# A change to a kernel

A Trainium2 kernel in raw Bass. Each change is traced through the code before it is run; then its result is given, and at the end why.

## The inputs

From the reference program:

~~~python
D_MODEL = 1024
BATCH = 1
SEQ = 256
DEPTH = 2
HEAD_DIM = 64
GLA_WIDTH = D_MODEL // 4
GLA_HEADS = GLA_WIDTH // HEAD_DIM
GLA_GATE_RANK = 16
GLA_GATE_TAU = 16.0
GLA_CHUNK = 16
SSD_WIDTH = D_MODEL // 2
SSD_HEADS = SSD_WIDTH // HEAD_DIM
SSD_GROUPS = 2
SSD_HEADS_PER_GROUP = SSD_HEADS // SSD_GROUPS
SSD_STATE = 64
SSD_CONV = 4
SSD_CHUNK = 64
SSD_XBC = SSD_WIDTH + 2 * SSD_GROUPS * SSD_STATE
RWKV_WIDTH = D_MODEL // 4
RWKV_HEADS = RWKV_WIDTH // HEAD_DIM
RWKV_DECAY_RANK = 64
RWKV_A_RANK = 64
RWKV_GATE_RANK = 128
RWKV_GN_EPS = 64e-5
MIX_WIDTH = GLA_WIDTH + SSD_WIDTH + RWKV_WIDTH
GLA_SPLITS = (GLA_WIDTH, GLA_WIDTH, GLA_WIDTH, GLA_WIDTH, GLA_GATE_RANK)
SSD_SPLITS = (SSD_WIDTH, SSD_XBC, SSD_HEADS)
RWKV_SPLITS = (RWKV_WIDTH, RWKV_WIDTH, RWKV_WIDTH, RWKV_DECAY_RANK, RWKV_A_RANK, RWKV_GATE_RANK)
GLA_COLS = sum(GLA_SPLITS)
SSD_COLS = sum(SSD_SPLITS)
RWKV_COLS = sum(RWKV_SPLITS)
N_IN = GLA_COLS + SSD_COLS + RWKV_COLS
N_EXPERTS = 16
TOP_K = 2
~~~

The reference program's inputs, by name, type and shape:

~~~text
x: float32 [1, 256, 1024]
w_in: float32 [2, 1024, 3352]
gla_w_alpha: float32 [2, 16, 256]
gla_b_alpha: float32 [2, 256]
gla_norm_g: float32 [2, 64]
ssd_conv_w: float32 [2, 4, 768]
ssd_conv_b: float32 [2, 768]
ssd_dt_bias: float32 [2, 8]
ssd_A_log: float32 [2, 8]
ssd_D: float32 [2, 8]
ssd_norm_g: float32 [2, 512]
rwkv_mu: float32 [2, 1024]
rwkv_w0: float32 [2, 256]
rwkv_w2: float32 [2, 64, 256]
rwkv_a0: float32 [2, 256]
rwkv_a2: float32 [2, 64, 256]
rwkv_g2: float32 [2, 128, 256]
rwkv_k_k: float32 [2, 256]
rwkv_k_a: float32 [2, 256]
rwkv_r_k: float32 [2, 4, 64]
rwkv_ln_g: float32 [2, 256]
rwkv_ln_b: float32 [2, 256]
w_out: float32 [2, 1024, 1024]
ln1_g: float32 [2, 1024]
ln1_b: float32 [2, 1024]
router_w: float32 [1024, 16]
router_b: float32 [16]
exp_w_gate: float32 [2, 16, 1024, 512]
exp_w_up: float32 [2, 16, 1024, 512]
exp_w_down: float32 [2, 16, 512, 1024]
ln2_g: float32 [2, 1024]
ln2_b: float32 [2, 1024]
~~~

## The kernel

This version passes the check below. Parts that the changes do not touch are left out, as marked.

~~~python
from contextlib import ExitStack
import concourse.bass as bass
import numpy as np
from concourse import mybir
ALU = mybir.AluOpType
ACT = mybir.ActivationFunctionType
AX = mybir.AxisListType
F32 = mybir.dt.float32
P = 128
HALF = 64
def hybrid_trunk(nc: bass.Bass, t: dict, out: bass.AP):
    L, D, N_IN = t["w_in"].shape
    S = t["x"].shape[1]
    TT = S // P
    KD = D // P
    NE = t["exp_w_gate"].shape[1]
# ... lines 17 to 29 left out
    EPG = NE // NG
# ... lines 31 to 44 left out
    SL = 64
    HS = SL // TT
    ROUNDS = S // SL
    GU = 8
    GG = 4
# ... lines 50 to 66 left out
    def expert_loads(l):
# ... lines 68 to 71 left out
        def down(e):
            src = t["exp_w_down"][l, e].rearrange("(p b) n -> p b n", b=FB)
            for h in range(2):
                yield f"down{e}", h, [(src[:, 2 * h:2 * h + 2, :], None)]
        yield from gate_up(0, 0)
        for e in range(NE):
            if e + 1 < NE:
                yield from gate_up(e, 1)
                yield from gate_up(e + 1, 0)
            if e + 2 == NE:
                yield from gate_up(e + 1, 1)
            yield from down(e)
# ... lines 84 to 96 left out
    slot_of, before, landed = [], [], []
    seen, holds, at = [0] * (NSLOT + MORE + ONCE), [None] * (NSLOT + MORE + ONCE), 0
    for n, (l, name, h, parts) in enumerate(loads):
# ... lines 100 to 103 left out
        elif (name, h) == ("rw0", 0):
            cycle, at = list(range(NSLOT)), min(range(0, NSLOT, 2), key=lambda b: holds[b]) if l else 0
        slot = cycle[at]
        at = (at + 1) % len(cycle)
# ... lines 108 to 114 left out
    with ExitStack() as ctx:
        def sb(name, shape, dt=F32):
            return ctx.enter_context(nc.sbuf_tensor(name, shape, dt))
        class Signal:
            def __init__(self, name, per=1):
                self.sem, self.per, self.given = ctx.enter_context(nc.semaphore(name)), per, 0
            def __call__(self, l, n=None):
                return self.sem, l * self.per + (self.per if n is None else n)
# ... lines 123 to 130 left out
        bank = [ctx.enter_context(nc.psum_tensor(f"bank{i}", [P, 512], F32)) for i in range(8)]
# ... lines 132 to 151 left out
        rout_w = sb("rout_w", [P, KD, NE])
        rout_b = sb("rout_b", [P, NE])
# ... lines 154 to 162 left out
        rt = sb("rt", [P, 6, TT, NE])
        rg = sb("rg", [P, 4, TT, NG])
        gate = sb("gate", [P, TT, NE])
# ... lines 166 to 169 left out
        sel_b = sb("sel_b", [P, TT, NE], mybir.dt.bfloat16)
        rout_pad = sb("rout_pad", [P, KD, 2 * NE])
        quarters = sb("quarters", [P, 2 * NE])
# ... lines 173 to 175 left out
        slot_col = sb("slot_col", [P, ROUNDS])
        ident_b = sb("ident_b", [P, P], mybir.dt.bfloat16)
        g_col = sb("g_col", [P, 2, GU])
        pos = sb("pos", [P, TT, NE])
# ... lines 180 to 232 left out
        mixers.close()
        ring_more = sb("ring_more", [P, MORE, 4, BCOL])
        ln2_rows = ring_more[:, 0].rearrange("p k n -> p (k n)").rearrange("p (a d) -> p a d", a=2)
        xg = sb("xg", [P, 3, GG, KD, SL])
        once = sb("once", [P, 4, BCOL])
# ... lines 238 to 244 stand in the diff
        slot_full = [ctx.enter_context(nc.semaphore(f"slot_full{i}")) for i in range(NSLOT + MORE)]
        rows_loaded = ctx.enter_context(nc.semaphore("rows_loaded"))
        slot_full += [rows_loaded] * ONCE
        x_moved = ctx.enter_context(nc.semaphore("x_moved"))
        small_loaded = ctx.enter_context(nc.semaphore("small_loaded"))
        out_ready = ctx.enter_context(nc.semaphore("out_ready"))
        ln_loaded = Signal("ln_loaded", 32)
        gn_loaded = Signal("gn_loaded", 32)
        masks_done = ctx.enter_context(nc.semaphore("masks_done"))
        s_small = ctx.enter_context(nc.semaphore("s_small"))
        rows_zero = ctx.enter_context(nc.semaphore("rows_zero"))
        pool_step = ctx.enter_context(nc.semaphore("pool_step"))
# ... lines 257 to 264 stand in the diff
                t_q=1, t_carry=1, t_srw=3, t_yrw=1, t_glaz=2, t_ssd_tm=3, t_edge=1, t_cb=1, t_seg=4, t_yssd=3,
                t_sssd=1, t_gkt=1, t_gsc=1, t_sgla=1, t_ygla=1, t_cat=4, t_mix=4, t_quarter=2, t_route=1, t_slots=1, t_first=KD, t_wgu=2 * NE, t_wd=2 * NE,
                t_pos=1, t_hid_more=NE * (ROUNDS - 1), t_y_more=NE * (ROUNDS - 1),
                v_proj=8, v_gates=2, v_ssmax=1, v_decay=1, v_ratio=1, v_bonus=1, v_kcm=1, v_bcm=1, v_rcm=1,
                v_pair=4, v_inv0=2, v_lvl=10, v_inv=10, v_q=1, v_carry=1, v_srw=3, v_gz=1, v_gcum=1, v_gqk=1,
# ... lines 270 to 275 left out
                s_edge=2, s_xs=3, s_rssd=2, s_gnr=1, s_rgla=1, s_cat=8, s_rstd=5, s_expl=1, s_pos=1).items():
            SIG[name] = Signal(name, per)
        for name, per in STEPS.items():
            SIG[name] = Signal(name, int(per * ROUNDS * NE))
        def done(name, l, n=None):
            assert n is None or 1 <= n <= SIG[name].per
            return SIG[name](l, n)
# ... lines 283 to 290 left out
        def last_use(l, name, h):
            kind = name.rstrip("0123456789")
            e = int(name[len(kind):] or 0)
            n = {"rw": 2 * e + 2, "xbc": 2 * e + 6, "qk": 10, "vg": 12, "z": 14, "out": e + 3,
                 "gate": 2 * e + h + 1, "up": 2 * e + h + 1, "down": 2 * e + h + 1}[kind]
            return {"out": "t_mix", "gate": "t_wgu", "up": "t_wgu", "down": "t_wd"}.get(kind, "t_proj"), l, n
# ... lines 297 to 301 left out
        def tile_(j):
            return slice(P * j, P * j + P)
# ... lines 304 to 311 left out
        def each(ap, n):
            return ap.unsqueeze(1).to_broadcast([P, n, ap.shape[-1]])
        def wide(ap, n):
            return ap.unsqueeze(2).to_broadcast([P, ap.shape[1], n])
        V, A, T, G = nc.vector, nc.scalar, nc.tensor, nc.gpsimd
# ... lines 317 to 325 left out
        CROWD = HS + 0.5
        b_hid, b_turn, b_y = (bank[4], bank[5]), bank[6], bank[7]
# ... lines 328 to 340 left out
        def units_in(g, rounds):
            return GU if rounds == 1 and g == 2 else GG
        def gather(g, k, out_, next_tile=None, units=GG):
            at, width = GG * (g % 2) * HS, units * HS
            for j in range(TT):
                if next_tile and j:
                    next_tile()
                for c in range(2):
                    cols = slice(KD * HALF * c + k, KD * HALF * (c + 1), KD)
                    m = T.matmul(out_[half(c), width * j:width * j + width], x_tm[:, j, cols], pick[:, j, at:at + width],
                                 start=True, stop=True)
            return m
        def steps_of(n, rounds):
            i = n % GG
            if n // GG + 1 == NE * rounds // GG:
                return (), ()
            if rounds > 1:
                return (), tuple(range(KD)) if i == GG - 1 else ()
            if n < GG:
                return (2 * i, 2 * i + 1), ()
            return ((2 * i,), (2 * i + 1,)) if n < GU else ((), ())
        first_bank = (7, 6, 5, 7, 6, 5, 6, 5)
        def first_out(k):
            return side_cols(bank[first_bank[k]], 0)
        def first_before(k):
            return max([i + 1 for i in range(k) if first_bank[i] == first_bank[k]], default=0)
        def side_cols(b, i):
            return b[:, GG * SL * i:GG * SL * i + GG * SL]
        def gates_at(n, rounds):
            return n + GU < NE * rounds + n % GU and n % GU == (GU // 2 if rounds == 1 else GU - 1)
        def gates_by(n, rounds):
            return 1 + n // GU + (gates_at(n, rounds) or n % GU > GU // 2 and rounds == 1 and n + GU < NE + n % GU)
        def pick_slots(g, rounds, tiles=range(TT)):
            per = GU // rounds
            for j in tiles:
                m = V.tensor_tensor(pick[:, j, :].rearrange("p (e s) -> p e s", e=per),
                                    slot_row[:, P * j:P * j + HS * rounds].unsqueeze(1).to_broadcast([P, per, HS * rounds]),
                                    pos[:, j, g * per:g * per + per].unsqueeze(2).to_broadcast([P, per, HS * rounds]),
                                    ALU.is_equal)
            return m
        class Steps:
            def __init__(self, l, rounds):
                self.l, self.rounds = l, rounds
            def at(self, name, n):
                return done(name, self.l, n * (ROUNDS // self.rounds))
            def mark(self, ins, name):
                return inc(ins, name, ROUNDS // self.rounds)
            def after_last(self, name, more, n):
                e, r = divmod(n, self.rounds)
# ... lines 390 to 397 left out
                if self.rounds == 1:
                    eng.sem_inc(SIG[name].sem, SIG[name].per)
        def buffer_of(g, rounds):
            if rounds > 1:
                return xg[:, 1]
# ... lines 403 to 412 stand in the diff
            return slice(SL * side_of(n, i), SL * side_of(n, i) + SL)
        def slot_w(l, name, h):
            q = index[l, name, h]
            return slot_ap(slot_of[q]), (slot_full[slot_of[q]], landed[q])
        def first_half(pe, l):
# ... lines 418 to 420 left out
            for k in range(4):
                pe.wait_ge(*done("s_first", l, k + 1))
                for i, w in enumerate((wg, wu)):
                    T.matmul(b_hid[0][half_of(0, i), :], xg[:, 1, 0, k, :], w[:, k, :], start=(k == 0), stop=False)
                if k == 1:
                    for later in range(4, KD):
                        pe.wait_ge(*done("s_first", l, first_before(later)))
                        inc(gather(0, later, first_out(later)), "t_first")
# ... lines 429 to 431 left out
        def experts_t(pe, l, rounds):
            N, st = NE * rounds, Steps(l, rounds)
            at, mark = st.at, st.mark
            def slot_gates(g):
                for u in range(0, GU, 2):
                    e = (g * GU + u) // rounds
                    for i in range(2):
                        for j in range(TT):
                            w = gate[:, j, e:e + 2] if rounds == 1 else gate[:, j, e:e + 1].to_broadcast([P, 2])
                            at_slot = SL * i + HS * j
                            m = T.matmul(b_y[at_slot:at_slot + HS, u:u + 2],
                                         pick[:, j, (u + i) * HS:(u + i) * HS + HS], w, start=True, stop=True)
                            if rounds == 1 and (g, u, i, j) == (0, 0, 0, 0):
                                inc(m, "t_wgu")
                mark(m, "t_gcol")
            def hidden(n, h):
                e, r = divmod(n, rounds)
                x = buffer_of(set_of(n, rounds), rounds)[:, n - GG * set_of(n, rounds)]
                b = b_hid[n % 2]
                if h == 0:
                    if n >= 2:
# ... lines 453 to 458 stand in the diff
                    pe.wait_ge(*at("s_xg", KD * (n // GG) + 4 * h + 4))
                ws = []
                for kind in ("gate", "up"):
                    w, full = slot_w(l, f"{kind}{e}", h)
                    pe.wait_ge(*full)
                    ws.append(w)
                for k in range(4):
                    if n == 0 and h == 1 and rounds == 1:
                        pe.wait_ge(*done("s_first", l, 4 + k + 1))
                    for i, w in enumerate(ws):
                        m = T.matmul(b[half_of(n, i), :], x[:, 4 * h + k, :], w[:, k, :],
                                     start=(h == 0 and k == 0), stop=(h == 1 and k == 3))
                if r == rounds - 1:
                    inc(m, "t_wgu")
                elif h == 1:
                    inc(m, "t_hid_more")
            def turn(n):
                pe.wait_ge(*at("v_gu", n + 1))
                if n:
                    pe.wait_ge(*at("v_he", n))
                for fb in range(FB):
                    m = T.transpose(b_turn[:, tile_(fb)], gu[:, fb::FB], ident[:])
                mark(m, "t_turn")
            def down(n, parts=(0, 1)):
                e, r = divmod(n, rounds)
# ... lines 484 to 494 stand in the diff
                    for fb in (2 * h, 2 * h + 1):
                        for hf in range(2):
                            m = T.matmul(b[SL * hf:SL * hf + SL, :], he[n % 2][:, fb, :], w[:, 2 * (fb % 2) + hf, :],
                                         start=(fb == 0), stop=(fb == FB - 1))
                    if r == rounds - 1:
                        inc(m, "t_wd")
                    elif h == 1:
# ... lines 502 to 525 stand in the diff
                pe.wait_ge(*done("s_first", l, KD))
            else:
                pe.wait_ge(*at("v_pick", 1))
                pe.wait_ge(*done("s_first", l))
                for k in range(KD):
                    if first_before(k):
                        pe.wait_ge(*at("s_xg", first_before(k)))
                    mark(gather(0, k, first_out(k)), "t_gather")
                pe.wait_ge(*at("s_xg", KD))
            pe.wait_ge(*at("v_pick", 1))
            slot_gates(0)
# ... lines 537 to 543 stand in the diff
                    hidden(n, 1)
                if 0 < n < N - 1:
# ... lines 546 to 553 stand in the diff
                if 0 < n < N - 1 and not turn_of_group:
                    hidden(n + 1, 0)
# ... lines 556 to 583 stand in the diff
                if rounds > 1 and n % GU == GU - 1 and behind:
                    pe.wait_ge(*at("s_yhi", n + 1))
                    pe.wait_ge(*at("v_ylo", n + 1))
                    slot_gates(g)
# ... lines 588 to 597 stand in the diff
            st.skip(pe, "t_y_more")
            if rounds == 1 and l < L - 1:
                keep_busy(7, 8)
        def affine_x1(out_, in_, l, k):
            return A.activation(out_.rearrange("p u (j s) -> p j u s", j=TT),
                                in_.rearrange("p (j u s) -> p j u s", u=out_.shape[1], j=TT), ACT.Identity,
                                scale=ln_cm[:, l, 0, k:k + 1], bias=ln_cm[:, l, 1, k:k + 1])
        def experts_s(act, l, rounds):
            N, st = NE * rounds, Steps(l, rounds)
            at, mark = st.at, st.mark
            def x_take(g, k, b):
                act.wait_ge(*at("t_gather", KD * g + k + 1))
                mark(affine_x1(buffer_of(g, rounds)[:, :, k, :], b, l, k), "s_xg")
            def silu(n):
                act.wait_ge(*at("t_turn", n + 1))
                if n:
                    act.wait_ge(*at("v_he", n))
                mark(A.activation(act_g, b_turn[:].rearrange("p (b a s) -> p b a s", b=FB, a=2)[:, :, side_of(n, 0)], ACT.Silu), "s_silu")
            def y_high(n):
                act.wait_ge(*st.after_last("t_wd", "t_y_more", n))
                if n:
                    act.wait_ge(*at("t_scat", n))
                mark(A.activation(y_hi[:], y_bank(n, N)[:], ACT.Copy), "s_yhi")
            if rounds == 1:
                st.have(act, "s_xg", KD)
            else:
                for k in range(KD):
                    x_take(0, k, first_out(k))
# ... lines 626 to 644 stand in the diff
            N, st = NE * rounds, Steps(l, rounds)
            at, mark = st.at, st.mark
            def picks(g):
                if g:
                    dve.wait_ge(*at("t_gather", 2 * KD * g))
                    dve.wait_ge(*at("t_gcol", g))
                elif rounds > 1:
                    dve.wait_ge(*done("t_first", l))
                if g == 0 and rounds == 1:
                    st.have(dve, "v_pick", 1)
                else:
                    mark(pick_slots(g, rounds), "v_pick")
            def gate_col(g):
                dve.wait_ge(*at("t_gcol", g + 1))
                mark(V.tensor_copy(g_col[0:SL, g % 2, 0:GU:2], b_y[0:SL, 0:GU:2]), "v_gcol")
                mark(V.tensor_copy(g_col[SL:P, g % 2, 1:GU:2], b_y[SL:P, 1:GU:2]), "v_gcol")
            def take_hidden(n):
                dve.wait_ge(*st.after_last("t_wgu", "t_hid_more", n))
                if n % GU == 0:
                    dve.wait_ge(*at("v_gcol", 2 * (n // GU) + 2))
                if n:
                    dve.wait_ge(*at("t_turn", n))
                mark(V.tensor_scalar(gu, b_hid[n % 2][:], g_col[:, n // GU % 2, n % GU:n % GU + 1], None, ALU.mult), "v_gu")
            def product(n):
                dve.wait_ge(*at("s_silu", n + 1))
                if n > 1:
                    dve.wait_ge(*st.after_last("t_wd", "t_y_more", n - 2))
                mark(V.tensor_tensor(he[n % 2], act_g, b_turn[:].rearrange("p (b a s) -> p b a s", b=FB, a=2)[:, :, side_of(n, 1)], ALU.mult),
                     "v_he")
            def y_low(n):
                dve.wait_ge(*at("s_yhi", n + 1))
# ... lines 676 to 705 stand in the diff
        da_again = sc[0][:, 0, 0:P]
        seg_left = sc[1][:, 0, 0:P]
        cum_rows = sc[1][:, 1, 0:P]
        seg_right = sc[0][:].rearrange("p b s -> p (b s)").rearrange("p (h s) -> p h s", h=4)
        def seg_w4(q):
# ... lines 711 to 731 left out
        def _(sp):
            for j in range(TT):
                sp.dma_start(x_tm[:, j, :], t["x"][0, tile_(j), :]).then_inc(x_moved, 16)
            def load_rows():
                sp.wait_ge(rows_zero, 2)
                for name, (at, per) in rows.items():
                    src = t[name]
                    if name == "gla_norm_g":
                        for h in range(2):
                            sp.dma_start(vec_rows[at:at + L, h * HD:(h + 1) * HD], src).then_inc(rows_loaded, 16)
                        continue
                    if name == "ssd_conv_w":
                        flat = src.rearrange("l k (b p) -> (l k b) p", p=P)
                    elif name == "rwkv_r_k":
# ... lines 746 to 766 left out
            for n, (l, name, h, parts) in enumerate(loads):
# ... lines 768 to 776 left out
                if before[n] is not None:
                    sp.wait_ge(*done(*last_use(*loads[before[n]][:3])))
                if slot >= NSLOT and (before[n] is None or loads[before[n]][0] < l):
                    sp.wait_ge(*done("t_cat", l))
                if n < 2:
# ... lines 782 to 784 left out
                    continue
                for src, c in parts:
                    dst = slot_ap(slot)
                    if c is None:
# ... lines 789 to 793 left out
            for n in range(2 * TT):
# ... lines 795 to 799 left out
                sp.dma_start(out[0, tile_(j), cs], x_tm[:, j, cs]).then_inc(x_moved, 16)
            sp.wait_ge(x_moved, 16 * 3 * TT)
        @block.gpsimd
        def _(pool):
# ... lines 804 to 820 left out
            for m in (ident2, head_ones, tri_incl, tri_after, tri_before, chunk_mask, level_mask, level0_tm,
                      scan_reset):
                one = 0.0 if m is level_mask else 1.0
# ... lines 824 to 830 left out
            step(G.tensor_copy(ident_b[:], ident[:]))
# ... lines 832 to 839 left out
            for q in range(4):
                step(G.tensor_copy(quarters[2 * NE * q:2 * NE * q + 2 * NE, :],
                                   ident[2 * NE * q:2 * NE * q + 2 * NE, 2 * NE * q:2 * NE * q + 2 * NE]))
# ... lines 843 to 852 left out
            for q in range(P // HS):
                step(G.iota(slot_col[HS * q:HS * q + HS, :], [[HS, ROUNDS]], base=1 + P * (q % TT), channel_multiplier=1,
# ... lines 855 to 876 left out
            step(G.tensor_copy(rout_pad[:, :, 0:NE], rout_w[:]))
# ... lines 878 to 892 left out
        def _(pe):
# ... lines 894 to 898 left out
            def residual(j, ks):
                for k in ks:
                    for hf in range(2):
                        T.matmul(bank[2 * j + hf][:].rearrange("p (c k) -> p k c", k=KD)[:, k], x_cm[:, k, tile_(j)],
                                 ident_a[:, half(hf)], start=(k == 0), stop=False, skip_group_check=True)
# ... lines 904 to 907 left out
            def turn_tile(j, banks, name):
                for k in range(KD):
                    b, i = divmod(k, KD // len(banks))
                    m = T.transpose(bank[banks[b]][:, tile_(i)], x_tm[:, j, k::KD], ident[:])
                    if i == KD // len(banks) - 1:
                        inc(m, name)
            def turn_x(l):
                for j in range(TT):
                    if l and j == 0:
                        pe.wait_ge(*done("s_rstd", l - 1, 4))
                    elif l:
                        pe.wait_ge(*done("v_z", l - 1, TT + 1))
                    turn_tile(j, x_banks[j], "t_x")
            def project(l, i, between=None):
                if i in (0, 1, 4, 7):
                    pass
                elif i < 10:
# ... lines 925 to 934 left out
                def tm(out_, j, c, n):
                    for k in range(KD):
                        if k == KD // 2 and between:
                            between()
                        m = T.matmul(out_, x_cm[:, k, tile_(j)], w[:, k, c:c + n], start=(k == 0), stop=(k == KD - 1))
# ... lines 940 to 945 left out
                elif i < 10:
# ... lines 947 to 951 left out
            for l in range(L):
# ... lines 953 to 986 left out
                for j in range(TT):
                    m = T.matmul(bank[4][:, j * RW:j * RW + RW], fac[3][:, 1, tile_(j)], g2_w[:],
# ... lines 989 to 994 left out
                def turned(dst, src):
                    for j in range(TT):
                        for b in range(2):
                            m = T.transpose(dst[:, j * RW + b * P:j * RW + b * P + P], src[:, b, tile_(j)], ident[:])
# ... lines 999 to 1009 left out
                for j in range(TT):
                    m = T.matmul(bank[4][:, P + SH * j:P + SH * j + SH], low[:, tile_(j)], dt_pick[:], start=True, stop=True)
# ... lines 1012 to 1017 left out
                for j in range(TT):
                    for b in range(2):
                        m = T.matmul(bank[4][:, j * NH + 2 * b:j * NH + 2 * b + 2], fac[0][:, b, tile_(j)],
# ... lines 1021 to 1088 left out
                for j in range(TT):
                    pe.wait_ge(*done("v_inv", l, 9 + j))
                    for h in range(NH):
                        for c in range(2):
                            m = T.matmul(bank[2 + j][half(c), tile_(h)], inv_t[half(c), j, by_row(h), :],
# ... lines 1094 to 1096 left out
                for j in range(TT):
                    for b in range(2):
                        m = T.transpose(bank[6][:, j * GW + b * P:j * GW + b * P + P], gla_k[:, b, tile_(j)], ident[:])
# ... lines 1100 to 1107 left out
                def gla_states():
# ... lines 1109 to 1111 left out
                    for c in range(NC - 1):
                        pc, j = halves(c)
                        for h in range(NH):
                            ps, b = halves(h)
                            hs = slice(h * HD, h * HD + HD)
                            m = T.matmul(bank[sgla_bank[c]][ps, (c * 2 + b) * HD:(c * 2 + b) * HD + HD], gla_kt[pc, j, hs],
# ... lines 1118 to 1121 left out
                for j in range(TT):
                    for h in range(NH):
                        ps, b = halves(h)
                        for c in range(2):
                            m = T.matmul(bank[(4, 3)[c]][ps, col(2 * j + b)], a_w1[half(c), j, h, 0, :],
                                         gmat[half(c), j, by_row(h), 0, 1, :], start=True, stop=True)
                inc(m, "t_q")
                for c in (1, 2):
                    pc, j = halves(c)
                    for h in range(NH):
                        ps, b = halves(h)
                        m = T.matmul(bank[6][ps, (b * 2 + c - 1) * HD:(b * 2 + c) * HD], a_w1[pc, j, h, 0, :],
# ... lines 1134 to 1143 left out
                def carried(c, h):
                    ps, b = halves(h)
                    return bank[srw_bank[c]][ps, (c * 2 + b) * HD:(c * 2 + b) * HD + HD]
# ... lines 1147 to 1159 left out
                def ssd_rows(j):
                    for b in range(4):
                        m = T.transpose(bank[j][:, tile_(b)], xbc[:, b, tile_(j)], ident[:])
# ... lines 1163 to 1167 left out
                for c in (1, 2):
                    pe.wait_ge(*done("v_srw", l, c))
                    for h in range(NH):
                        ps, b = halves(h)
                        m = T.matmul(carried(c, h), tm_t[ps, b, c - 1, :], st_rw[ps, b, c, :], start=False, stop=True,
# ... lines 1173 to 1176 left out
                inc(T.transpose(bank[6][:, 0:P], xbc[:, 4, tile_(0)], ident[:]), "t_ssd_tm")
# ... lines 1178 to 1184 left out
                for g in range(2):
                    ps = slice(HALF * g, HALF * g + HALF)
                    for j in range(TT):
                        m = T.matmul(bank[3][:, (j * 2 + g) * P:(j * 2 + g) * P + P], xbc[ps, 4, tile_(j)],
                                     xbc[ps, 5, tile_(j)], start=True, stop=True)
# ... lines 1190 to 1193 left out
                def from_state(out_, q, st, name):
                    for par in range(2):
                        for c in range(1, NC):
                            pc, j = halves(c)
                            for h in (par, par + 2):
                                ps, b = halves(h)
                                m = T.matmul(out_[pc, j * RW + h * HD:j * RW + h * HD + HD],
                                             q[ps, b, c * CH:c * CH + CH], st[ps, b, c, :], start=False,
# ... lines 1202 to 1221 left out
                def ssd_state():
                    pe.wait_ge(*done("v_xw", l))
                    for g in range(2):
                        ps = slice(HALF * g, HALF * g + HALF)
                        m = T.matmul(bank[6][ps, 0:4 * HD], b_tm[:, ps], xw[:, 4 * HD * g:4 * HD * g + 4 * HD],
# ... lines 1227 to 1243 left out
                def mix(j, hf, part):
                    w = weights(l, f"out{hf}")
                    for b in part:
                        m = T.matmul(bank[4 + 2 * hf + j][:], x_cm[:, b, tile_(j)], w[:, b, :], start=(b == 0),
# ... lines 1248 to 1254 left out
                for g in range(2):
                    ps = slice(HALF * g, HALF * g + HALF)
                    m = T.matmul(bank[2][:, 4 * HD * g:4 * HD * g + 4 * HD], xbc[ps, 5, tile_(1)], st_ssd[ps, :],
# ... lines 1258 to 1277 left out
                for j in range(TT):
                    for hf in range(2):
                        mix(j, hf, range(2, 6))
# ... lines 1281 to 1285 left out
                for j in range(TT):
# ... lines 1287 to 1289 left out
                    for k in range(KD):
                        part = slice(2 * NE * (k % 4), 2 * NE * (k % 4) + 2 * NE)
                        m = T.matmul(bank[5 + 2 * j][part, 0:P], rout_pad[:, k, :], x_cm[:, k, tile_(j)],
# ... lines 1293 to 1296 left out
                for j in range(TT):
                    pe.wait_ge(*done("v_quarter", l, j + 1))
                    m = T.matmul(bank[6][:, j * 2 * NE:j * 2 * NE + 2 * NE], logit_q[:, j, :], quarters[:], start=True, stop=True)
# ... lines 1300 to 1304 left out
                T.matmul(bank[5][:, 0:TT * NE], tri_b[:], chosen, start=True, stop=True)
                inc(T.matmul(bank[5][:, TT * NE:2 * TT * NE], ones_b[:], chosen, start=True, stop=True), "t_slots")
                residual(1, range(KD - 2, KD))
                pe.wait_ge(*done("v_first", l, 1))
                for k in range(4):
                    if k == 2:
                        pe.wait_ge(*done("v_flag", l))
                    elif k:
# ... lines 1313 to 1315 left out
                    inc(gather(0, k, first_out(k), next_tile=None if k else lambda: pe.wait_ge(*done("v_first", l, 2))), "t_first")
# ... lines 1317 to 1328 left out
        def _(dve):
# ... lines 1330 to 1336 left out
            def x_entry(l):
                if l == 0:
                    for j in range(TT):
                        for i in (0, 2):
                            dve.wait_ge(*done("t_x", l, 4 * j + i + 1))
                            ins = V.tensor_copy(x_cm[:, 2 * i:2 * i + 2, tile_(j)],
# ... lines 1343 to 1345 left out
                for j in range(TT):
                    for i in (1, 3):
                        dve.wait_ge(*done("t_x", l, 4 * j + i + 1))
                        for k in (2 * i, 2 * i + 1):
                            ins = affine_cm(x_cm[:, k, tile_(j)], bank[x_banks[j][i]][:, tile_(k % 2)], l - 1, 1, k)
# ... lines 1351 to 1360 left out
            for dst, name, sc_, off in ((om_mu, "rwkv_mu", -1.0, 1.0), (om_ka, "rwkv_k_a", -1.0, 1.0),
# ... lines 1362 to 1364 left out
                if dst is not neg_a0:
# ... lines 1366 to 1385 left out
            def layer_norm(l, which):
                def sums(j, hf):
                    if which == 0:
                        dve.wait_ge(*done("t_mix", l, 2 * j + hf + 1))
                    else:
                        dve.wait_ge(*done("t_scat", l))
                    if which:
                        c.add(V.bn_stats(bn6[:, j, hf, :], bank[2 * j + hf][:]))
                    else:
                        cs = slice(hf * 512, hf * 512 + 512)
                        do(V.scalar_tensor_tensor(out=x_tm[:, j, cs], in0=x_tm[:, j, cs], scalar=ALPHA,
                                                  in1=bank[4 + 2 * hf + j][:],
                                                  op0=ALU.mult, op1=ALU.add))
                        c.add(V.bn_stats(bn6[:, j, hf, :], x_tm[:, j, cs]))
                    if hf:
# ... lines 1401 to 1405 left out
                def standardize(j):
                    dve.wait_ge(*done("s_rstd", l, 2 * which + j + 1 + (which * j if l < L - 1 else 0)))
                    if which:
                        for hf in range(2):
                            ins = V.tensor_scalar(x_tm[:, j, BCOL * hf:BCOL * hf + BCOL], bank[2 * j + hf][:], bn2[:, j, 0:1],
                                                  bn2[:, j, 1:2], ALU.subtract, ALU.mult)
                            if hf == 0:
# ... lines 1413 to 1422 left out
                def out_half(j, hf):
                    cs = slice(hf * 512, hf * 512 + 512)
                    dve.wait_ge(*done("s_rstd", l, 2 * which + j + 1 + (which * j if l < L - 1 else 0)))
                    do(V.scalar_tensor_tensor(out=x_tm[:, j, cs], in0=bank[2 * j + hf][:], scalar=bn2[:, j, 0:1],
# ... lines 1427 to 1433 left out
                def x1_entry(j, banks):
                    n = KD // len(x1_banks[j])
                    for b in banks:
                        dve.wait_ge(*done("t_x", l, 8 + 2 * j + b + 1))
                        for i in range(n):
                            ins = affine_cm(x_cm[:, b * n + i, tile_(j)], bank[x1_banks[j][b]][:, tile_(i)], l, 0, b * n + i)
# ... lines 1440 to 1465 left out
            for l in range(L):
# ... lines 1467 to 1562 left out
                for r in range(2):
                    c.add(V.tensor_tensor(inv[:, :, 2 * r:2 * r + 2], bank[2 + r][:, 0:2 * P].rearrange("p (t b s) -> p t b s", t=TT, b=2),
                                          level0_tm[:].unsqueeze(1).unsqueeze(1).to_broadcast([P, TT, 2, CH]), ALU.mult))
# ... lines 1566 to 1596 left out
                def da_by_rows():
                    dve.wait_ge(*done("v_gqk", l))
                    dve.wait_ge(*done("v_da", l))
                    inc(V.tensor_copy(da_again.rearrange("p (q r h) -> p q r h", q=4, r=8),
                                      da[:].rearrange("p j (g h) -> p (j g) h", h=4).unsqueeze(2).to_broadcast([P, 4, 8, 4])), "v_lhs")
# ... lines 1602 to 1653 left out
                inc(V.tensor_tensor(seg_right, cum_rows.unsqueeze(1).to_broadcast([P, 4, P]),
                                    row_head[:].unsqueeze(2).to_broadcast([P, 4, P]), ALU.mult), "v_lhs")
# ... lines 1656 to 1757 left out
                def ranks(out_, v, n, K):
                    shape = [P, n, K, K]
                    d = pairs[:, 0:n * K * K].rearrange("p (m a b) -> p m a b", a=K, b=K)
                    do(V.tensor_tensor(d, v.unsqueeze(2).to_broadcast(shape), v.unsqueeze(3).to_broadcast(shape), ALU.subtract))
                    do(V.tensor_tensor(d, d, least[:].rearrange("p (a b) -> p a b", a=K).unsqueeze(1).to_broadcast(shape), ALU.is_ge))
# ... lines 1763 to 1775 left out
                for j in range(TT):
                    do(V.scalar_tensor_tensor(out=pos[:, j], in0=bank[5][:, NE * j:NE * j + NE], scalar=1.0 + P * j,
                                              in1=rank[:, j], op0=ALU.add, op1=ALU.mult))
                    inc(pick_slots(0, 1, (j,)), "v_first")
                do(V.tensor_reduce(rms_s[:, 0, 1:2], bank[5][:, TT * NE:2 * TT * NE], AX.X, ALU.max))
# ... lines 1781 to 1784 left out
                do(V.tensor_tensor(gate[:], gate[:], wide(rms_s[:, :, 0], NE), ALU.mult))
# ... lines 1786 to 1792 left out
        def _(act):
# ... lines 1794 to 1800 left out
            for j in range(TT):
                for i in (1, 3):
                    act.wait_ge(*done("t_x", 0, 4 * j + i + 1))
                    inc(A.activation(x_cm[:, 2 * i:2 * i + 2, tile_(j)],
# ... lines 1805 to 1808 left out
            def x_entry(l, j, i):
                act.wait_ge(*done("t_x", l, 4 * j + i + 1))
                src = bank[x_banks[j][i]]
                for k in (2 * i, 2 * i + 1):
                    ins = affine_cm(x_cm[:, k, tile_(j)], src[:, tile_(k % 2)], l - 1, 1, k)
# ... lines 1814 to 2045 left out
~~~

## The check

Each version is built for the chip and then run in the instruction-level simulator with its race detector on. The run must end, and the outputs must be finite and agree with the reference within bounds. A version can fail by a data race, a semaphore race, a deadlock, NaN or inf, wrong values, a read of memory that it has not written, or a refusal by the build. The simulator fills memory that was never written with NaN and refuses most reads of bytes that still belong to an earlier tile.

## Change 1, to the kernel above

~~~diff
--- before.py
+++ after.py
@@ -238,7 +238,8 @@
         logit_q = xg[:, 1, 0].rearrange("p k s -> p (k s)")[:, 0:TT * P].rearrange("p (j s) -> p j s", j=TT)
         pick = sb("pick", [P, TT, GU * HS])
         pos_t = sb("pos_t", [NE, S], mybir.dt.bfloat16)
-        pick_t = sb("pick_t", [P, P], F32R)
+        PB = 4
+        pick_t = sb("pick_t", [P, PB, P], F32R)
         gu = x_cm[:, 0:2].rearrange("p k s -> p (k s)")
         act_g = x_cm[:, 2].rearrange("p (b s) -> p b s", b=FB)
         he = [x_cm[:, 3 + i].rearrange("p (b s) -> p b s", b=FB) for i in range(2)]
@@ -257,8 +258,8 @@
         vec_turned = ctx.enter_context(nc.semaphore("vec_turned"))
         vec_ready = ctx.enter_context(nc.semaphore("vec_ready"))
         SIG = {}
-        STEPS = dict(t_gather=2, t_gcol=1 / GU, t_turn=1, t_scat=1, t_prow=1,
-                     v_pick=1 / GU, v_gcol=2 / GU, v_gu=1, v_he=1, v_pick_t=1, v_ylo=1,
+        STEPS = dict(t_gather=2, t_gcol=1 / GU, t_turn=1, t_scat=1, t_prow=1 / PB,
+                     v_pick=1 / GU, v_gcol=2 / GU, v_gu=1, v_he=1, v_pick_t=1 / PB, v_ylo=1,
                      s_xg=2, s_silu=1, s_yhi=1)
         for name, per in dict(
                 t_x=14, t_proj=14, t_lowrank=4, t_turned=5, t_pair=2, t_ltm=1, t_mv=2, t_lp=10, t_inv=10, t_xa=2,
@@ -403,10 +404,8 @@
             return (xg[:, 1], xg[:, 0], xg[:, 1:3].rearrange("p a u k s -> p (a u) k s"))[g]
         def set_of(n, rounds):
             return n // GG if rounds > 1 else min(n // GG, 2)
-        def row_bank(n, N):
-            return b_hid[n % 2] if n == N - 1 else b_y
         def y_bank(n, N):
-            return b_hid[N % 2] if n == N - 1 else b_y
+            return b_hid[N % 2] if n == N - 1 and N > NE else b_y
         def side_of(n, i):
             return i if n % 2 else 1 - i
         def half_of(n, i):
@@ -453,6 +452,8 @@
                         pe.wait_ge(*at("v_gu", n - 1))
                     if rounds > 1 and n % GG == 0:
                         pe.wait_ge(*at("s_xg", KD * (n // GG + 1)))
+                    if rounds == 1 and 2 <= n < GG + 2:
+                        pe.wait_ge(*at("s_xg", KD + 2 * (n - 2) + 2))
                 if rounds == 1 and h == 0 and GG + 2 <= n < GU + 2:
                     pe.wait_ge(*at("s_xg", 2 * KD + 2 * (n - 2 - GG) + 2))
                 if rounds == 1 and n in (GG, GU):
@@ -484,11 +485,12 @@
                 b = y_bank(n, N)
                 if 0 in parts:
                     pe.wait_ge(*at("v_he", n + 1))
-                    if n == N - 1:
-                        pe.wait_ge(*at("v_pick_t", n))
-                    elif n:
+                    if n and b is b_y:
                         pe.wait_ge(*at("s_yhi", n))
                         pe.wait_ge(*at("v_ylo", n))
+                    if rounds == 1:
+                        pe.wait_ge(*at("v_gcol", 2 * gates_by(n, 1)))
+                        pe.wait_ge(*at("v_pick_t", n // PB + 1))
                 for h in parts:
                     w, full = slot_w(l, f"down{e}", h)
                     pe.wait_ge(*full)
@@ -502,24 +504,25 @@
                         inc(m, "t_y_more")
             def scatter(n):
                 pe.wait_ge(*at("s_yhi", n + 1))
-                pe.wait_ge(*at("v_pick_t", n + 1))
+                pe.wait_ge(*at("v_pick_t", n // PB + 1))
                 for y in (y_hi, y_lo):
                     if y is y_lo:
                         pe.wait_ge(*at("v_ylo", n + 1))
                     for j in range(TT):
                         for hf in range(2):
                             ps = slice(SL * hf + HS * j, SL * hf + HS * j + HS)
-                            m = T.matmul(bank[2 * j + hf][:], pick_t[ps, :], y[ps, :], start=False,
+                            m = T.matmul(bank[2 * j + hf][:], pick_t[ps, n % PB, :], y[ps, :], start=False,
                                          stop=(n == N - 1 and y is y_lo), skip_group_check=True)
                 mark(m, "t_scat")
-            def position_row(n):
-                e = n // rounds
+            def position_rows(n):
                 if n == 0:
                     pe.wait_ge(*at("v_gcol", 2))
                     pe.wait_ge(*done("s_pos", l))
-                for q in range(P // HS):
-                    m = T.matmul(row_bank(n, N)[HS * q:HS * q + HS, 0:P], ident_b[0:NE, e:e + 1].to_broadcast([NE, HS]),
-                                 pos_t[:, tile_(q % TT)], start=True, stop=True)
+                for i in range(PB):
+                    e = (n + i) // rounds
+                    for q in range(P // HS):
+                        m = T.matmul(b_y[HS * q:HS * q + HS, P * i:P * i + P], ident_b[0:NE, e:e + 1].to_broadcast([NE, HS]),
+                                     pos_t[:, tile_(q % TT)], start=True, stop=True)
                 mark(m, "t_prow")
             if rounds == 1:
                 st.have(pe, "t_gather", KD)
@@ -537,7 +540,37 @@
             for j in range(TT):
                 m = T.transpose(b_turn[0:NE, tile_(j)], pos[:, j, :], ident[:])
             inc(m, "t_pos")
-            for n in range(N):
+            def plain():
+                for n in range(N):
+                    inside, behind = steps_of(n, 1)
+                    after = n // GG + 1
+                    hidden(n, 1)
+                    if n:
+                        down(n - 1)
+                    turn(n)
+                    for k in inside:
+                        if k == 0:
+                            pe.wait_ge(*at("v_pick", after // 2 + 1))
+                        into = side_cols(b_hid[n % 2], k % 2) if after == 1 else b_hid[n % 2]
+                        mark(gather(after, k, into, units=units_in(after, 1)), "t_gather")
+                    if n < N - 1:
+                        hidden(n + 1, 0)
+                    if n:
+                        scatter(n - 1)
+                    if n % PB == 0:
+                        position_rows(n)
+                    if gates_at(n, 1):
+                        pe.wait_ge(*at("v_gcol", 2 * (n // GU + 1)))
+                        pe.wait_ge(*at("v_pick_t", n // PB + 1))
+                        slot_gates(n // GU + 1)
+                    for k in behind:
+                        pe.wait_ge(*at("s_xg", KD * after + k))
+                        mark(gather(after, k, b_hid[n % 2], units=GU), "t_gather")
+                down(N - 1)
+                scatter(N - 1)
+            if rounds == 1:
+                plain()
+            for n in range(N if rounds > 1 else 0):
                 g = n // GU + 1
                 inside, behind = steps_of(n, rounds)
                 if n < N - 1:
@@ -546,8 +579,9 @@
                     scatter(n - 1)
                 if n == 0:
                     hidden(1, 0)
+                if n % PB == 0:
+                    position_rows(n)
                 if n < N - 1:
-                    position_row(n)
                     turn(n)
                 turn_of_group = rounds > 1 and bool(behind)
                 after = n // GG + 1
@@ -556,28 +590,12 @@
                 if n == N - 2:
                     hidden(N - 1, 1)
                     turn(N - 1)
-                    position_row(N - 1)
-                for k in inside:
-                    if k == 0:
-                        pe.wait_ge(*at("v_pick", after // 2 + 1))
-                    into = side_cols(b_hid[n % 2], k % 2) if after == 1 else b_hid[n % 2]
-                    mark(gather(after, k, into, units=units_in(after, rounds)), "t_gather")
-                if gates_at(n, rounds) and rounds == 1:
-                    pe.wait_ge(*at("v_gcol", 2 * g))
-                    pe.wait_ge(*at("v_pick_t", n + 1))
-                    slot_gates(g)
-                if rounds == 1:
-                    pe.wait_ge(*at("v_gcol", 2 * gates_by(n, rounds)))
                 if n < N - 1:
                     down(n)
                 for k in behind:
                     if k == 0:
                         pe.wait_ge(*at("v_pick", after // 2 + 1))
-                        pe.wait_ge(*at("v_pick_t", n + 1))
-                    if rounds == 1:
-                        pe.wait_ge(*at("s_xg", KD * after + k))
-                        mark(gather(after, k, b_hid[n % 2], units=GU), "t_gather")
-                        continue
+                        pe.wait_ge(*at("v_pick_t", n // PB + 1))
                     if k > 1:
                         pe.wait_ge(*at("s_xg", KD * after + k - 1))
                     mark(gather(after, k, side_cols(b_hid[(n + k) % 2], 0)), "t_gather")
@@ -588,10 +606,11 @@
                     pe.wait_ge(*at("v_gcol", 2 * g + 2))
                 if turn_of_group:
                     hidden(n + 1, 0)
-            down(N - 1, (0,))
-            scatter(N - 2)
-            down(N - 1, (1,))
-            scatter(N - 1)
+            if rounds > 1:
+                down(N - 1, (0,))
+                scatter(N - 2)
+                down(N - 1, (1,))
+                scatter(N - 1)
             if rounds == 1:
                 st.have(pe, "t_gather", KD)
             st.skip(pe, "t_hid_more")
@@ -626,19 +645,27 @@
             act.wait_ge(*done("t_pos", l))
             inc(A.activation(pos_t[:], b_turn[0:NE, 0:S], ACT.Copy), "s_pos")
             A.preload_act_table_set("silu_and_others")
-            for n in range(N):
+            for n in range(N if rounds == 1 else 0):
+                if n:
+                    y_high(n - 1)
+                silu(n)
+                after = n // GG + 1
+                for ks in steps_of(n, 1):
+                    for k in ks:
+                        act.wait_ge(*at("t_gather", KD * after + ks[-1] + 1))
+                        x_take(after, k, side_cols(b_hid[n % 2], k % 2) if after == 1 else b_hid[n % 2][:])
+            if rounds == 1:
+                y_high(N - 1)
+            for n in range(N if rounds > 1 else 0):
                 if n < N - 1:
                     silu(n)
                 if n == N - 2:
                     silu(N - 1)
                 inside, behind = steps_of(n, rounds)
                 after = n // GG + 1
-                for k in inside:
-                    act.wait_ge(*at("t_gather", KD * after + inside[-1] + 1))
-                    x_take(after, k, side_cols(b_hid[n % 2], k % 2) if after == 1 else b_hid[n % 2][:])
                 y_high(n)
                 for k in behind:
-                    x_take(after, k, b_hid[n % 2][:] if rounds == 1 else side_cols(b_hid[(n + k) % 2], 0))
+                    x_take(after, k, side_cols(b_hid[(n + k) % 2], 0))
             if rounds == 1:
                 st.have(act, "s_xg", KD)
         def experts_v(dve, l, rounds):
@@ -676,30 +703,43 @@
                 if n:
                     dve.wait_ge(*at("t_scat", n))
                 mark(V.tensor_tensor(y_lo[:], y_bank(n, N)[:], y_hi[:].bitcast(F32), ALU.subtract), "v_ylo")
-            def turned_pick(n):
-                e, r = divmod(n, rounds)
-                dve.wait_ge(*at("t_prow", n + 1))
+            def turned_picks(n):
+                dve.wait_ge(*at("t_prow", n // PB + 1))
                 if n:
                     dve.wait_ge(*at("t_scat", n))
-                mark(V.tensor_scalar(pick_t[:], row_bank(n, N)[:, 0:P], slot_col[:, r:r + 1], None, ALU.is_equal), "v_pick_t")
+                if rounds == 1:
+                    m = V.tensor_scalar(pick_t[:].rearrange("p i s -> p (i s)"), b_y[:, 0:PB * P], slot_col[:, 0:1], None, ALU.is_equal)
+                else:
+                    for i in range(PB):
+                        r = (n + i) % rounds
+                        m = V.tensor_scalar(pick_t[:, i, :], b_y[:, P * i:P * i + P], slot_col[:, r:r + 1], None, ALU.is_equal)
+                mark(m, "v_pick_t")
             picks(0)
             gate_col(0)
-            for n in range(N):
+            for n in range(N if rounds == 1 else 0):
+                take_hidden(n)
+                if n:
+                    y_low(n - 1)
+                product(n)
+                if n % PB == 0:
+                    turned_picks(n)
+                if gates_at(n + 1, 1):
+                    picks(n // GU + 1)
+                if gates_at(n, 1):
+                    gate_col(n // GU + 1)
+            if rounds == 1:
+                y_low(N - 1)
+            for n in range(N if rounds > 1 else 0):
                 g = n // GU + 1
                 if n < N - 1:
                     take_hidden(n)
-                    turned_pick(n)
+                    if n % PB == 0:
+                        turned_picks(n)
                     product(n)
-                if rounds == 1 and gates_at(n + 1, rounds):
-                    picks(g)
                 if n == N - 2:
                     take_hidden(N - 1)
                     product(N - 1)
-                if gates_at(n, rounds) and rounds == 1:
-                    gate_col(g)
                 y_low(n)
-                if n == N - 2:
-                    turned_pick(N - 1)
                 if gates_at(n, rounds) and rounds > 1:
                     picks(g)
                     gate_col(g)
~~~

### Trace

1. Hunks in diff order.
- `pick_t` grows from [P, P] to [P, 4, P] F32R, which adds 1536 bytes per partition.
- `STEPS`: `t_prow` and `v_pick_t` become 1/PB.
- `row_bank` is gone. `y_bank` returns `b_y` for every n when N == NE.
- `hidden` gains an `s_xg` wait for 2 <= n < 6 with rounds == 1.
- `down` has new waits: `v_gcol` and `v_pick_t` for rounds == 1, and no `v_pick_t` for n == N-1.
- `scatter` reads `pick_t[ps, n % PB, :]`. `position_rows` fills 512 columns of `b_y`.
- PE gets `plain()` for rounds == 1, and the old loop is kept for rounds > 1.
- The tail downs and scatters move under rounds > 1.
- ACT and DVE loops are split the same way, and `turned_picks` replaces `turned_pick`.

2. Do the counts close? ROUNDS = 256/64 = 4 and NE = 16. `t_prow` per layer is int(64/4) = 16. With rounds 1 there are calls at n = 0, 4, 8, 12, each marking 4, giving 16. With rounds 4 there are 16 calls marking 1 each. `v_pick_t` is the same. The largest wait is 15 // 4 + 1 = 4, scaled to 16, inside the assert. `s_xg` in rounds 1 is 8 had, 8, 8 and 8 had, times 4 = 128 = 2*64. `v_gcol` is 4 marks of 4 = 16. `v_pick` is (1 + 1)*4 = 8. All agree.

3. Bank `b_y` in `plain()`.
- Trip 0: `position_rows(0)` waits `v_gcol` 2, so the slot gates have been read. DVE `turned_picks(0)` waits `t_prow` 1.
- Trip 1: `down(0)` waits `v_he` 1, `v_gcol` 2 and `v_pick_t` 1 before overwriting the rows.
- Trip 4: `down(3)` writes, `scatter(3)` waits `s_yhi` 4 and `v_ylo` 4, then `position_rows(4)` writes. `slot_gates(1)` waits `v_pick_t` 2. At trip 5, `down(4)` has gates_by(4) = 2, so it waits `v_gcol` 4.
- Trip 15: `down(14)`, then after the loop `down(15)` waits `s_yhi` 15 and `v_ylo` 15.
The column range 0:512 is exactly one bank, and each quadrant is written at a 32-partition start.

4. `pick_t`: `turned_picks(4)` waits `t_scat` 4, so scatters 0 to 3 have finished reading. The scatters at 4 to 7 wait `v_pick_t` 2. That reuse is ordered.

5. `b_hid` with gathers. At trip 0, `turn(0)` waits `v_gu` 1, and gathers k = 0, 1 then go into `b_hid[0]`. `hidden(2, 0)` at trip 1 waits `s_xg` 8 + 2 = 10, which covers both takes. `hidden(5, 0)` waits 16. At trip 4 gather k = 0 is inside and k = 1 behind after `s_xg` 17. `hidden(6, 0)` waits 18 and `hidden(9, 0)` waits 24. The new wait lines replace what the order used to give.

6. Pick group 1: DVE `picks(1)` at n = 3 waits `t_gather` 16 and `t_gcol` 1. PE waits `v_pick` 2 at k == 0 of trip 4, ahead of `slot_gates(1)`. Group 2 takes overwrite `xg[:, 1]` only after `t_gather` 17, behind `hidden(3, 1)` in PE order, and matmuls complete in program order.

7. `he`, `act_g`, `gu`: `product(n)` waits `t_wd` of n-2, issued at PE trip n-1. `silu(n)` waits `v_he` n. `take_hidden(n)` waits `t_turn` n. These are ordered.

8. Is there a cycle? PE trip n needs `v_he` n and `v_ylo` n-1 for `down(n-1)`, both from DVE trip n-1. `turn(n)` needs `v_gu` n+1, which needs only `hidden(n, 1)` and `t_turn` n. ACT `y_high(n-1)` needs `down(n-1)`, which is ahead of `turn(n)`. DVE `y_low(n-1)` needs `s_yhi` n and `t_scat` n-1, from PE trip n-1. `scatter(n-1)` then gets `v_ylo` n. `turned_picks(0)` needs `position_rows(0)`, reached after `hidden(1, 0)`, which waits on nothing from DVE. No cycle shows.

9. Bank `b_turn` on the first trip. Before the loop PE writes `T.transpose(b_turn[0:NE, tile_(j)], pos[:, j, :], ident[:])` and increments `t_pos`. ACT waits `t_pos` and reads `b_turn[0:NE, 0:S]` into `pos_t`, incrementing `s_pos`. Which wait keeps PE's next write of `b_turn` behind that read? The only printed PE wait on `s_pos` is in `position_rows` at n == 0. The old loop called `position_row(0)` before `turn(0)`. `plain()` calls `hidden(0, 1)`, then `turn(0)`, and `position_rows(0)` only after `hidden(1, 0)`.

10. Could something else order it? `turn(0)` waits `v_gu` 1, and its `if n:` guard skips `v_he`. `v_gu` 1 comes from `take_hidden(0)`, which waits the hidden count, `v_gcol` 2 and no `t_turn`. `gate_col(0)` waits `t_gcol` 1, a PE increment. `hidden(0, 1)` waits weights and `s_first` up to 8. Those `s_first` steps feed the x tiles, and PE waits `s_first` KD before `slot_gates(0)`, hence before `t_pos` is even given. They cannot follow the `s_pos` activation. ACT's `silu(0)` waits `t_turn` 1, which lies after the write. No path runs from the ACT read to `turn(0)`. Both touch partitions 0 to 15, columns 0 to 255, of `bank[6]`. The PSUM page of the Trainium skill says two engines on one bank and quadrant must be kept apart by a semaphore. The race stays open.

11. Rounds > 1: `position_rows(0)` precedes `turn(0)`, so `s_pos` is waited there. `turned_picks` precedes `product`, so `v_he` n+1 covers the `b_y` read before `down(n)`. For n = 63, `down` uses `b_hid[0]`, read by `take_hidden(62)`, and `turn(63)` waited `v_gu` 64. This path closes.

12. Operands: the merged `tensor_scalar` reads one PSUM input of 512 columns and writes F32R in SBUF, as the single one did. The space total cannot be formed from the printed lines, and growth is 1.5 KiB.

13. Weighing: the slots, counts and bank reuse hold. The one fault is the lost order between ACT's copy of the position transposes and `turn(0)` in the one-round path. That path serves layers where no tile holds more than 32 tokens of one expert, against a mean of 16, so it should be taken. The missing order exists on every schedule there. In time the copy may well finish first, so values could be right, but a race detector should report the unordered pair. The forecast is a data race on `b_turn`.

Verdict before the run: it fails with a data race (chance of passing: 8 in 100).

### Result

The version failed with a data race.

~~~text
PsumBankConflict: PSUM bank conflict (core 0): PE WRITE(bank6) and the earlier Activation READ(bank6) both use PSUM bank 6, partitions 0-31, and nothing orders them: the earlier instruction is Activation instruction #136 and engine PE is only synchronized with Activation instructions through #135.
Prior Instruction I-16778 : ACT Activation wait:S[t_pos]>=1 out=[dt.bfloat16@pos_t_set:[[256, 16], [1, 256]]] in=[dt.float32@bank6_set:[[512, 16], [1, 256]], 0, 1, 0] func=ActivationFunctionType.Copy  update:S[s_pos]++1
Current Instruction I-1952 :  PE Matmult wait:S[v_gu]>=4 out=[dt.float32@bank6_set:[[512, 128], [1, 128]]] in=[dt.float32@ident_set:[[128, 128], [1, 128]], dt.float32@x_cm_set:[[2048, 128], [4, 128]]] start_tensor_calc=True stop_tensor_calc=True is_transpose=True tile_size=(128, 128) tile_position=(0, 0) 
~~~

## Trying a fix

Steps 9 and 10 found this fault. The Activation copy #136, `bank6` into `pos_t` behind `t_pos` 1, is unordered before `turn(0)`: that transpose waits `v_gu` 4, one step scaled by four, and leaves PE synchronized only through #135. The `s_pos` wait must precede the transpose.

~~~diff
--- before.py
+++ after.py
@@ -475,4 +475,6 @@
                     inc(m, "t_hid_more")
             def turn(n):
+                if n == 0:
+                    pe.wait_ge(*done("s_pos", l))
                 pe.wait_ge(*at("v_gu", n + 1))
                 if n:
~~~

`turn(0)` now follows the copy into `pos_t` in both paths. The copy needs only `t_pos` and earlier Activation work, all before `turn(0)`, so no cycle arises, and no count or space total changes. In the rounds > 1 path the wait repeats one already passed. Rechecking `b_y`, `b_hid`, `pick_t` and the `xg` takes shows no second gap. The main risk is a fault resting on left-out lines, such as the weight ring's depth against the new order of downs. Chance of passing: 87 in 100.

The patched version failed with a data race.

~~~text
RaceCondition: Single-core race (core 0)
WRITE(xg) without proper synchronization with prior op READ(xg) which is PE instruction #952, but this WRITE is only synchronized with PE instructions through #951.
Prior Instruction I-1968 :  PE Matmult wait:S[rows_loaded]>=240 out=[dt.float32@bank5_set:[[512, 64], [1, 512]]] in=[dt.float32@xg_set:[[6144, 128], [1, 512]], dt.float32@xg_set+2560:[[6144, 128], [1, 64]]] start_tensor_calc=True stop_tensor_calc=False tile_size=(128, 64) tile_position=(0, 0) 
Current Instruction I-16788 : ACT Activation out=[dt.float32@xg_set:[[6144, 128], [32, 2], [512, 4], [1, 32]]] in=[dt.float32@bank4_set:[[512, 128], [1, 256]], dt.float32@ln_cm_set+8:[[64, 128], [1, 1]], dt.float32@ln_cm_set:[[64, 128], [1, 1]], 0] func=ActivationFunctionType.Identity  update:S[s_xg]+=4
~~~

### A second try, on top of the first

The `bank6` race is gone; a second fault that it hid now shows. The ACT write is `x_take(1, 0, ...)` of trip 0, from `bank4` into `xg[:, 0]`. PE #952 is the first matmul of `hidden(1, 0)`: it starts `bank5`, takes `xg` at 2560 (2048 + 512, unit 1 of `xg[:, 1]`) and streams 512 columns from offset 0. Its wait on `rows_loaded` 240 marks a `ONCE` slot, so one very likely lies in `xg[:, 0]`. ACT waits only for the gathers of trip 0. The old loop issued `hidden(1, 0)` before them; in `plain()` it follows `for k in inside`, so nothing orders this read before the take. `hidden(1, 0)` must precede the gathers again, at trip 0 only; later trips touch weights already past that slot.

~~~diff
--- before.py
+++ after.py
@@ -551,4 +551,6 @@
                         down(n - 1)
                     turn(n)
+                    if n == 0:
+                        hidden(1, 0)
                     for k in inside:
                         if k == 0:
@@ -556,5 +558,5 @@
                         into = side_cols(b_hid[n % 2], k % 2) if after == 1 else b_hid[n % 2]
                         mark(gather(after, k, into, units=units_in(after, 1)), "t_gather")
-                    if n < N - 1:
+                    if 0 < n < N - 1:
                         hidden(n + 1, 0)
                     if n:
~~~

The gathers' `t_gather` marks now follow every matmul of `hidden(1, 0)` in PE order, so the ACT takes into `xg[:, 0]` are ordered behind the weight reads. That call waits only for its weights and `s_xg` steps already had, writes `b_hid[1]` while the gathers use `b_hid[0]`, and leaves all counts unchanged. The remaining risk is another `ONCE` slot, perhaps in `xg[:, 2]`, or a ring reuse in left-out lines; the early experts are read well before trip 4. Chance of passing: 84 in 100.

The patched version passed the check.

The run confirms, in the simulator only and not on a chip, that the wait and the earlier `hidden(1, 0)` together cure both races. It gives up the order `plain()` had at trip 0. The second message itself shows the matmul reading its 512 weight columns from `xg` at offset 0; only the line that places the slot there is left out. The claim that later trips are past that slot rests on left-out lines and on the pass. Two forecasts were wrong: "shows no second gap", since the `xg` take was one, and "`s_xg` steps already had", since with one round the guards leave `hidden(1, 0)` no `s_xg` wait. The second try's "must precede" is too strict: a wait of the takes on a signal that PE gives after `hidden(1, 0)` would also order the read.

## Why change 1 failed

The rule for the first fault is the PSUM page's in the Trainium skill: two engines on one bank and quadrant need an order. The passing kernel called `position_row(0)`, which carries the `s_pos` wait, before `turn(0)`, and that protected the bank.

By that page the hardware does not arbitrate, so a chip could return wrong data or `PSUM_COLLISION` if the two overlap. Whether they would overlap in time was not run.

The second fault has its own rule: one engine may overwrite SBUF that another reads only when the write is ordered, directly or through other engines, behind a signal that shows the last such read complete. The takes wait on `t_gather`. In the passing kernel `hidden(1, 0)` preceded the gathers in PE order, so that one signal covered its reads too.

The trace in hindsight. The forecast was right that the version fails, and by a real cause. Step 9 decided it by asking which wait holds `turn(0)` behind ACT's copy. Step 10 closed the alternatives through `v_gu`, `s_first`, `t_gcol` and `t_turn`. The trace missed the second race, on `xg`.

Several phrases are false. Step 13 says "The one fault is the lost order"; the first try's run showed another. Step 5 says "The new wait lines replace what the order used to give"; they guard `b_hid`, and none holds the trip 0 takes into `xg[:, 0]` behind `hidden(1, 0)`.

Step 8 says that `v_gu` n+1 "needs only `hidden(n, 1)` and `t_turn` n"; at n = 0 and n = 8 `take_hidden` also waits `v_gcol` 2 and 4, through its `if n % GU == 0:`. Step 1 says of `down`: "no `v_pick_t` for n == N-1". With one round, `down(15)` waits `v_pick_t` at 15 // 4 + 1 = 4, scaled to 16; only the many-round path lacks it.

The counts in steps 2 to 6 hold when recounted. The result settles step 13's doubt over which path runs: `v_gu>=4` is the one-round scaling. Step 12 left the space total open; the build did produce a program. The no-cycle reading in step 8 is supported only by the patched version's pass.

To carry over. When a loop is rewritten and a call moves later, list every bank or buffer that its waits protected and every buffer that it reads, on the first trip above all, and check each write to them that now comes before it or is no longer ordered after it.
